# A change to a kernel

A Trainium2 kernel in Tile. Each change is traced through the code before it is run; then its result is given, and at the end why.

## The inputs

From the reference program:

~~~python
D_MODEL = 1024
BATCH = 1
SEQ = 1024
DEPTH = 1
CHUNK = 64
N_META = 16
BLOCK = math.gcd(N_META, CHUNK)
N_MIXERS = 2
N_LAYERS_A = (DEPTH + N_MIXERS - 1) // N_MIXERS
N_LAYERS_B = DEPTH // N_MIXERS
EPS = 1e-6
D_FF = 2816
A_HEADS = 8
A_DK = D_MODEL // 2 // A_HEADS
A_DV = D_MODEL // A_HEADS
A_CONV = 4
A_QK = A_HEADS * A_DK
A_V = A_HEADS * A_DV
A_COLS = 2 * A_QK + 2 * A_V + 2 * A_HEADS
B_HEADS = 8
B_DK = 128
B_DV = D_MODEL // B_HEADS
B_F = B_HEADS * B_DK
B_I = B_HEADS * B_DV
B_COLS = 2 * B_F + 2 * B_I
kernel_name = 'hybrid_mlstm_hgrn2_macaron_trunk'
_drawn_inputs = setup_inputs
def setup_inputs(seed: int = 0) -> dict:
    key = jax.random.key(seed)
    ks = jax.random.split(key, 16)
    f32 = jnp.float32
    x = jax.random.normal(ks[0], (BATCH, SEQ, D_MODEL), f32)
    meta_tokens = jax.random.normal(ks[1], (N_META, D_MODEL), f32)
    norm_gains = 1.0 + 0.1 * jax.random.normal(ks[2], (DEPTH, 6, D_MODEL), f32)
    ffn_w_in = jax.random.normal(ks[3], (DEPTH, 2, D_MODEL, 2 * D_FF), f32) * D_MODEL ** -0.5
    ffn_w_out = jax.random.normal(ks[4], (DEPTH, 2, D_FF, D_MODEL), f32) * D_FF ** -0.5
    a_w_in = jax.random.normal(ks[5], (N_LAYERS_A, D_MODEL, A_COLS), f32) * D_MODEL ** -0.5
    a_conv_w = jax.random.normal(ks[6], (N_LAYERS_A, A_CONV, 2 * A_QK), f32) * A_CONV ** -0.5
    a_conv_b = 0.01 * jax.random.normal(ks[7], (N_LAYERS_A, 2 * A_QK), f32)
    i_bias = 0.1 * jax.random.normal(ks[8], (N_LAYERS_A, A_HEADS), f32)
    f_bias_a = jnp.linspace(3.0, 6.0, A_HEADS, dtype=f32)[None, :] + 0.1 * jax.random.normal(ks[9], (N_LAYERS_A, A_HEADS), f32)
    a_gate_b = jnp.concatenate([i_bias, f_bias_a], axis=-1)
    a_w_out = jax.random.normal(ks[10], (N_LAYERS_A, A_V, D_MODEL), f32) * A_V ** -0.5
    b_w_in = jax.random.normal(ks[11], (N_LAYERS_B, D_MODEL, B_COLS), f32) * D_MODEL ** -0.5
    b_f_bias = 0.1 * jax.random.normal(ks[12], (N_LAYERS_B, B_F), f32)
    b_lb_raw = 0.5 * jax.random.normal(ks[13], (DEPTH, B_F), f32)
    b_g_norm = 1.0 + 0.1 * jax.random.normal(ks[14], (N_LAYERS_B, B_I), f32)
    b_w_out = jax.random.normal(ks[15], (N_LAYERS_B, B_I, D_MODEL), f32) * B_I ** -0.5
    return {'x': x, 'meta_tokens': meta_tokens, 'norm_gains': norm_gains, 'ffn_w_in': ffn_w_in,
            'ffn_w_out': ffn_w_out, 'a_w_in': a_w_in, 'a_conv_w': a_conv_w, 'a_conv_b': a_conv_b,
            'a_gate_b': a_gate_b, 'a_w_out': a_w_out, 'b_w_in': b_w_in, 'b_f_bias': b_f_bias,
            'b_lb_raw': b_lb_raw, 'b_g_norm': b_g_norm, 'b_w_out': b_w_out}
def setup_inputs(seed=0):
    import zlib
    import numpy as np
    out = dict(_drawn_inputs(seed))
    spreads = {}
    factors = {'a_conv_b': 3.946}
    for name, (base, spread) in spreads.items():
        noise = np.random.default_rng([zlib.crc32(name.encode()), seed]).standard_normal(out[name].shape)
        drawn = base * np.exp(spread * noise) if base else spread * noise
        out[name] = __import__('jax').numpy.asarray(drawn.astype(out[name].dtype))
    for name, factor in factors.items():
        out[name] = (out[name] * factor).astype(out[name].dtype)
    return out
~~~

## The kernel

This version passes the check below. Parts that the changes do not touch are left out, as marked.

~~~python
from collections import deque
from contextlib import ExitStack
import numpy as np
import concourse.bass as bass
import concourse.tile as tile
from concourse import mybir
from concourse._compat import with_exitstack
F32 = mybir.dt.float32
F32R = mybir.dt.float32r
BF16 = mybir.dt.bfloat16
I32 = mybir.dt.int32
AF = mybir.ActivationFunctionType
ALU = mybir.AluOpType
PSUM = bass.MemoryType.PSUM
DRAM = bass.MemoryType.DRAM
P = 128
KT = 8
D = 1024
NF = 22
NMETA = 16
T = 1040
HEADS = 8
# ... lines 23 to 28 stand in the diff
        self.i, self.n, self.meta, self.s0 = i, n, meta, s0
        self.subs = [(0, n)] if n <= 512 else [(0, n // 2), (n // 2, n - n // 2)]
    def part(self, s0, n):
        return Half(self.i, n, 0, self.s0 + s0)
@with_exitstack
def trunk(ctx: ExitStack, tc: tile.TileContext, xa, xb, w1, w2, wqk, wv, wog, wo, par, cst, out):
    nc = tc.nc
# ... lines 36 to 62 stand in the diff
    h2 = [dram.tile([P, KT, 512], F32, name=f"h2_{h.i}") for h in halves]
    vd = dram.tile([9, P, D], F32, name="vd")
# ... lines 65 to 84 stand in the diff
                    break
                except StopIteration:
                    tasks.popleft()
# ... lines 88 to 114 stand in the diff
        if done < n:
            w.append((done, n - done, n - 128))
        return w
    def rstd(src, n, scale, name, ret, fast=False, r=None, by_pool=0):
        acc = tmp(f"{name}_acc")
        for k in range(KT):
            if k == 0:
                act.square(acc[:, :n], src(k))
            else:
                sq = tmp(f"{name}_sq{k}")
                act.square(sq[:, :n], src(k))
                (vec if fast and k >= by_pool else pool).tensor_tensor(acc[:, :n], acc[:, :n], sq[:, :n], ALU.add)
# ... lines 127 to 133 left out
        ps = small.tile([P, 512], F32, name=f"{name}_ms", tag="ps")
        for j, (_, _, w0) in enumerate(win):
# ... lines 136 to 143 left out
        for _ in range(3):
# ... lines 145 to 149 left out
        for _ in range(1 if fast else 3):
# ... lines 151 to 153 left out
        for j in range(0, nw, 4):
            pb = small.tile([P, 512], F32, name=f"{name}_rb{j}", tag="ps")
            part = win[j : j + 4]
            for jj, (t0, m, w0) in enumerate(part):
                pe.matmul(
                    pb[:, jj * 128 : jj * 128 + m],
                    lhsT=y[:, j + jj : j + jj + 1].to_broadcast([P, P]),
                    rhs=ident[:, t0 - w0 : t0 - w0 + m],
                    start=True,
                    stop=True,
                )
            a, b = part[0][0], part[-1][0] + part[-1][1]
            act.copy(r[:, a:b], pb[:, : b - a])
        ret.append(r)
        yield
# ... lines 169 to 204 stand in the diff
        yield from rstd(lambda k: rs[:, k, b.s0 : e], n, scale, name, ret, fast)
        r = ret[0]
        for k in range(KT):
            y = rs[:, k, b.s0 : e]
            if fast:
                act.activation(y, y, AF.Copy, scale=gains[:, gi, k : k + 1])
        for k in (0, 1, 2, 3, 4, 7, 5, 6) if fast else range(KT):
            y = rs[:, k, b.s0 : e]
            if fast:
                (pool if k == 7 else vec).tensor_tensor(y, y, r[:, :n], ALU.mult)
            else:
                vec.scalar_tensor_tensor(y, y, gains[:, gi, k : k + 1], r[:, :n], ALU.mult, ALU.mult)
            (pool if not fast or k in (0, 2, 7) else vec).tensor_tensor(y, y, res(k), ALU.add)
            if not fast:
                queue.dma_start(out[b.i, :, k, b.s0 : e], y)
            elif k in (1, 3, 5, 6):
                j = k - k % 2
# ... lines 222 to 375 stand in the diff
            for c in range(0, n, 512):
                m = min(512, n - c)
                f = tmp(f"{name}_f")
                sp.dma_start(f[:p, :m], cst[:p, c0 + c : c0 + c + m])
                act.copy(t[:, c : c + m], f[:p, :m])
            return t
        idb = const("idb", 0, [P, P], BF16)
        mask = const("mask", 128, [P, P], BF16)
        selflat = const("sel", 256, [40, HEADS, P], F32R)
        sel = selflat.rearrange("p (h c) -> p h c", c=P)
        state = mc.tile([P, 4, 130], F32, name="state")
        halo = mc.tile([P, KT, 4], F32, name="halo")
        va = mc.tile([P, HEADS, 130], F32, name="va")
        pool.memset(va[:, :, 128:130], 1.0)
        mext = mc.tile([8, 530], F32, name="mext")
        mlast = mc.tile([8, 1], F32, name="mlast")
        pool.memset(mlast, 0.0)
        NM = mc.tile([40, 528], F32R, name="nm")
        WI = mc.tile([40, 512], F32R, name="wi")
        AE = mc.tile([40, 528], F32, name="ae")
        z40 = tmp("z40")
        pool.memset(z40[:40, :528], 0.0)
        act.copy(NM, z40[:40, :528])
        act.copy(WI, z40[:40, :512])
        pool.memset(AE, 0.0)
        pool.memset(halo, 0.0)
        def fm(h, name, every=2):
            w = next_w()
            ps = big.tile([P, 1024], F32, name=f"{name}_ps", tag="big")
            for k in range(KT):
                for pi, (wp_, xp_) in enumerate(PASSES):
# ... lines 407 to 413 stand in the diff
                        )
                if k % every == every - 1:
                    tick()
            return ps
        def psv(h, ps, p0=0, p1=P):
            if h.n > 512:
                return ps[p0:p1].rearrange("p (s c) -> p s c", s=2)[:, :, : h.n // 2]
# ... lines 421 to 423 left out
        def gates(h, gt, ps_of):
# ... lines 425 to 428 left out
            def part(j):
                return w[:, 40 * j : 40 * j + 8 * nc_].rearrange("p (c g) -> p c g", g=8)
# ... lines 431 to 469 left out
            prev = mext[:, o : o + 512].rearrange("p (c t) -> p c t", t=P)[:, :, 0:1].to_broadcast([8, 4, P])
# ... lines 471 to 476 left out
        def keys_queries(h):
            n = h.n
            for c in (4, 5, 6, 7, 0, 1, 2, 3):
# ... lines 480 to 484 left out
                ac = tmp("zacc")
                vec.tensor_scalar(
                    ac[:, :n], zc[:, 3 : 3 + n], convw[:, 3, c : c + 1], convb[:, c : c + 1], ALU.mult, ALU.add
                )
                for j in range(3):
                    vec.scalar_tensor_tensor(
                        ac[:, :n], zc[:, j : j + n], convw[:, j, c : c + 1], ac[:, :n], ALU.mult, ALU.add
                    )
                act.activation(R[h.i][:, c, :], ac[:, :n], AF.Silu)
        def values(h, parts):
# ... lines 495 to 501 stand in the diff
                    ps = small.tile([P, 512], F32, name="pv", tag="ps")
                    for k in range(KT):
                        for pi, (wp_, xp_) in enumerate(PASSES):
# ... lines 505 to 511 stand in the diff
                        if k % 4 == 3:
                            tick()
                    vt = tmp("vt")
                    act.copy(vt[:L, :VW], ps[:L, :VW])
                    sp.dma_start(vd[ci, :L, g * VW - 16 + v0 : (g + 1) * VW - 16], vt[:L, v0:VW])
                    if g == 0:
                        if not got:
                            gates_t = tmp("gates_t")
                            pool.memset(gates_t[:, :200], 0.0)
                        gt = gates_t[:, 40 * len(got) : 40 * len(got) + 40]
                        vec.tensor_copy(gt[:L, 0:8], vt[:L, 0:8])
                        vec.tensor_copy(gt[:L, 32:40], vt[:L, 8:16])
                        got.append((t0, L))
                if g == 0:
                    tasks.appendleft(gates(h, gates_t, got))
        def out_gates(h):
            n = h.n
            for c in range(KT):
                ps = fm(h, f"wog{h.i}_{c}")
                e = tmp("oge")
                act.activation(sbv(h, e[:, :n]), psv(h, ps), AF.Sigmoid)
                sp.dma_start(
                    ogd[4 * h.i : 4 * h.i + 4, :, c].rearrange("c p t -> p c t"),
                    e[:, h.meta : n].rearrange("p (c t) -> p c t", t=P),
                )
        def scan_chunk(h, c):
            meta = c < 0
            L = NMETA if meta else P
            t0 = 0 if meta else h.meta + c * P
            ci = 0 if meta else 1 + 4 * h.i + c
            qk = R[h.i]
            sp.dma_start(va[:L, :, 0:128], vd[ci, :L].rearrange("t (h v) -> t h v", h=HEADS))
            ps = small.tile([P, 512], F32, name="pat", tag="ps")
            pe.transpose(ps[:L, 0:40], AE[:, t0 : t0 + L], ident[:40, :40])
            at = mp.tile([P, 40], F32, name="at", tag="at")
            vec.tensor_copy(at[:L], ps[:L, 0:40])
            ps = small.tile([P, 512], F32, name="pkt", tag="ps")
            for j in range(4):
                pe.transpose(ps[:L, j * P : (j + 1) * P], qk[:, 4 + j, t0 : t0 + L], ident)
            kw = mp.tile([P, HEADS, DK], F32, name="kw", tag="kw", bufs=1)
            kwf = kw.rearrange("p h d -> p (h d)")
            act.copy(kwf[:L], ps[:L])
            yield
            if meta:
                pd = small.tile([P, 512], F32, name="pdm", tag="ps")
# ... lines 557 to 563 stand in the diff
                act.activation(wm[:L], wm[:L], AF.Exp)
                vec.tensor_tensor(kw[:L], kw[:L], wm[:L].unsqueeze(2).to_broadcast([L, HEADS, DK]), ALU.mult)
                yield
            else:
                o = c * P
                pw = small.tile([P, 512], F32, name="pw", tag="ps")
                for j in range(4):
# ... lines 571 to 573 left out
                qs = mp.tile([P, 4, P], F32, name="qs", tag="qs", bufs=1)
# ... lines 575 to 579 left out
                for g in range(2):
                    pd = small.tile([P, 512], F32, name="pdd", tag="ps")
# ... lines 582 to 604 left out
                for g, j0, G in ((0, 0, 3), (1, 0, 3), (0, 3, 1), (1, 3, 1)):
                    r0 = g * DK
                    pn = small.tile([P, 512], F32, name="pn", tag="ps")
                    hs = slice(2 * j0 + g, 2 * (j0 + G - 1) + g + 1, 2)
# ... lines 609 to 624 left out
            for j0 in (0, 3):
                pu = small.tile([P, 512], F32, name="pu_", tag="ps")
                js = range(j0, min(j0 + 3, 4))
                for j in js:
                    for e in range(2):
                        pe.matmul(pu[e * DK : (e + 1) * DK, (j - j0) * 129 : (j - j0 + 1) * 129],
                                  lhsT=kw[:L, 2 * j + e], rhs=va[:L, 2 * j + e, 0:129], start=True, stop=True)
                for j in js:
                    src = pu[:, (j - j0) * 129 : (j - j0 + 1) * 129]
                    if meta:
                        vec.tensor_copy(state[:, j, 0:129], src)
                    else:
                        vec.scalar_tensor_tensor(state[:, j, 0:129], state[:, j, 0:129], dec[:, j : j + 1], src,
                                                 ALU.mult, ALU.add)
            yield
            if meta:
                return
            og = wr.tile([P, KT, P], F32, name="og", tag="raw")
            sp.dma_start(og, ogd[4 * h.i + c])
            for g in range(2):
                py = small.tile([P, 512], F32, name="py", tag="ps")
                for hh in range(4):
                    pe.transpose(py[:, hh * P : (hh + 1) * P], yt[:, 4 * g + hh], ident)
                t = tmp("yo")
                tv = t[:, :512].rearrange("p (j t) -> p j t", j=4)
                vec.tensor_tensor(tv, py.rearrange("p (j t) -> p j t", j=4), og[:, 4 * g : 4 * g + 4], ALU.mult)
                split_to(xh[h.i][:, 0, 4 * g : 4 * g + 4, c * P : (c + 1) * P],
                         xh[h.i][:, 1, 4 * g : 4 * g + 4, c * P : (c + 1) * P], tv)
# ... lines 653 to 667 stand in the diff
        out_gates(A)
        finish()
# ... lines 670 to 722 stand in the diff
    xt = x.reshape(T, KT, P).transpose(2, 1, 0)
    def tiles(w):
# ... lines 725 to 731 stand in the diff
    par = np.zeros((P, 104), np.float32)
    par[:, 0:48] = f["norm_gains"][0].reshape(6, KT, P).transpose(2, 0, 1).reshape(P, 48)
    par[:, 48:80] = f["a_conv_w"][0].reshape(4, KT, P).transpose(2, 0, 1).reshape(P, 32)
    par[:, 80:88] = f["a_conv_b"][0].reshape(KT, P).T
    par[:, 88:104] = f["a_gate_b"][0]
    cst = np.zeros((P, 1280 + 1056), np.float32)
    cst[:, 0:128] = np.eye(P)
    cst[:, 128:256] = np.where(np.arange(P)[:, None] <= np.arange(P)[None, :], 0.0, -1e30)
    for h in range(8):
        cst[[h, 32 + h], 256 + h * P : 256 + (h + 1) * P] = 1.0
    cst[0:8, 1280:] = 1.0
# ... lines 743 to 745 left out
        "xa": xt[:, :, :528], "xb": xt[:, :, 528:], "w1": w1, "w2": w2, "wqk": tiles(wa[:, 0:1024]), "wv": wv,
        "wog": tiles(wa[:, 2048:3072]), "wo": tiles(f["a_w_out"][0]), "par": par, "cst": cst,
    }
def kernel(**inputs):
# ... lines 750 to 753 left out
    args = [nc.dram_tensor(k, a.shape, mybir.dt.from_np(a.dtype), kind="ExternalInput").ap() for k, a in arrays.items()]
    args.append(nc.dram_tensor("out", (2, P, KT, 512), F32, kind="ExternalOutput").ap())
# ... lines 756 to 760 left out
~~~

## The check

Each version is built for the chip and then run in the instruction-level simulator with its race detector on. The run must end, and the outputs must be finite and agree with the reference within bounds. A version can fail by a data race, a semaphore race, a deadlock, NaN or inf, wrong values, a read of memory that it has not written, or a refusal by the build. The simulator fills memory that was never written with NaN and refuses most reads of bytes that still belong to an earlier tile. Tile gives a tile its slot at its first write; tiles of one tag take their slots in the order in which the code first writes them, while other ready work may be reordered; a deadlock over slots is found when the kernel is built.

## Change 1, to the kernel above

~~~diff
--- before.py
+++ after.py
@@ -23,6 +23,7 @@
 DK = 64
 EPS = 1e-6
 VW = 260
+SL = 520
 PASSES = ((0, 0), (0, 1), (1, 0))
 class Half:
     def __init__(self, i, n, meta=0, s0=0):
@@ -36,27 +37,28 @@
     vec, act, pool, pe, sp = nc.vector, nc.scalar, nc.gpsimd, nc.tensor, nc.sync
     cp = ctx.enter_context(tc.tile_pool(name="cp", bufs=1))
     slab = ctx.enter_context(tc.tile_pool(name="slab", bufs=1))
-    wr = ctx.enter_context(tc.tile_pool(name="wr", bufs=3))
-    ws = ctx.enter_context(tc.tile_pool(name="ws", bufs=4))
-    tp = ctx.enter_context(tc.tile_pool(name="tp", bufs=6))
+    wr = ctx.enter_context(tc.tile_pool(name="wr", bufs=4))
+    wc = ctx.enter_context(tc.tile_pool(name="wc", bufs=9))
+    tp = ctx.enter_context(tc.tile_pool(name="tp", bufs=8))
     st = ctx.enter_context(tc.tile_pool(name="st", bufs=2))
     big = ctx.enter_context(tc.tile_pool(name="big", bufs=2, space=PSUM))
     small = ctx.enter_context(tc.tile_pool(name="small", bufs=4, space=PSUM))
     dram = ctx.enter_context(tc.tile_pool(name="dram", bufs=1, space=DRAM))
+    def stage(name, side, bufs=1):
+        es = ExitStack()
+        return es, es.enter_context(tc.tile_pool(name=name, bufs=bufs, side=side, reuse_waits="tile"))
     A, B = Half(0, 528, NMETA), Half(1, 512, 0)
+    C, E = Half(0, 512), Half(1, 512)
     halves = [A, B]
-    hin = [xa, xb]
-    xh = [slab.tile([P, 2, KT, h.n], F32R, name=f"xh{h.i}") for h in halves]
     R = [slab.tile([P, KT, h.n], F32, name=f"r{h.i}") for h in halves]
-    def load_x(b, src, ks=range(0, KT, 2)):
-        for k in ks:
-            sp.dma_start(R[b.i][:, k : k + 2], src[:, k : k + 2])
+    xh = [None, None]
     pk = cp.tile([P, 104], F32, name="pk")
     gains = pk[:, 0:48].rearrange("p (i k) -> p i k", k=KT)
     convw = pk[:, 48:80].rearrange("p (j k) -> p j k", k=KT)
     convb = pk[:, 80:88]
     ident = cp.tile([P, P], F32, name="ident")
     ones = cp.tile([P, 1], F32, name="ones")
+    rn = [cp.tile([P, h.n], F32, name=f"rn{h.i}") for h in halves]
     vec.memset(ones, 1.0)
     act.activation(cp.tile([P, 1], F32, name="table"), ones, AF.Silu)
     h1 = [dram.tile([P, KT, 512], F32, name=f"h1_{h.i}") for h in halves]
@@ -65,20 +67,9 @@
     ogd = dram.tile([8, P, KT, P], F32, name="ogd")
     def tmp(name):
         return tp.tile([P, 532], F32, name=name, tag="tmp")
-    def load_w(src, name, wpool, rpool, pieces=1, **kw):
-        n = src.shape[-1]
-        raw = rpool.tile([P, 4 * VW], F32, name=f"{name}_raw", tag="raw")[:, :n]
-        w = wpool.tile([P, 2, n], F32R, name=name, tag="w", **kw)
-        for c in range(0, n, n // pieces):
-            c = slice(c, c + n // pieces)
-            sp.dma_start(raw[:, c], src[..., c])
-            act.copy(w[:, 0, c], raw[:, c])
-            vec.tensor_tensor(w[:, 1, c], raw[:, c], w[:, 0, c].bitcast(F32), ALU.subtract)
-        return w
     tasks = deque()
-    rate = [1]
     def tick(n=1):
-        for _ in range(n * rate[0]):
+        for _ in range(n):
             while tasks:
                 try:
                     next(tasks[0])
@@ -88,27 +79,106 @@
     def finish():
         while tasks:
             tick()
-    FB, F1, FT, FE = 16, 4, 16, 19
-    order = []
-    def ffn_order(li, first, joint, last):
-        return [(w1[li, f, :, j], f"w1_{li}_{f}_{j}") for f in (*first, *joint, *last) for j in range(2)]
+    def split_w(src, name):
+        n = src.shape[-1]
+        t = wc.tile([P, 2, SL], F32R, name=name, tag="w")
+        act.copy(t[:, 0, :n], src)
+        vec.tensor_tensor(t[:, 1, :n], src, t[:, 0, :n].bitcast(F32), ALU.subtract)
+        return t
+    def raw_w(src, name):
+        t = wr.tile([P, 2 * SL], F32, name=f"{name}_raw", tag="raw")[:, : src.shape[-1]]
+        sp.dma_start(t, src)
+        return t
+    class Plain:
+        raws = 1
+        def __init__(self, src, name):
+            self.src, self.name = src, name
+            n = src.shape[-1]
+            m = SL if n == 2 * SL else 512
+            self.cuts = [(c, min(c + m, n)) for c in range(0, n, m)]
+            self.slots = len(self.cuts)
+        def fetch(self):
+            self.raw = raw_w(self.src, self.name)
+        def prep(self):
+            return [split_w(self.raw[:, a:b], f"{self.name}_{a}") for a, b in self.cuts]
+        frees = 1
+    class Pair:
+        def __init__(self, li, f, tag, sums):
+            self.li, self.f, self.name, self.sums = li, f, f"w1{tag}_{li}_{f}", sums
+            self.s = None
+        def fetch(self):
+            self.g, self.u = (raw_w(w1[self.li, self.f, :, j], f"{self.name}_{j}") for j in range(2))
+        def part(self, i):
+            g, u = self.g, self.u
+            if i in (0, 1):
+                return g[:, 512 * i : 512 * i + 512]
+            if i == 3:
+                return u[:, 512:1024]
+            if self.s is None:
+                self.s = s = [self.sums.tile([P, 512], F32, name=f"{self.name}_s{j}", tag=f"s{j}") for j in range(4)]
+                pool.tensor_tensor(s[0], u[:, 0:512], u[:, 512:1024], ALU.add)
+                pool.tensor_tensor(s[1], s[0], g[:, 0:512], ALU.subtract)
+                pool.tensor_tensor(s[3], g[:, 512:1024], s[1], ALU.subtract)
+                pool.tensor_tensor(s[2], g[:, 0:512], u[:, 0:512], ALU.subtract)
+            return self.s[{4: 0, 5: 1, 6: 2, 2: 3}[i]]
+    class Product:
+        slots = 1
+        def __init__(self, pair, i):
+            self.pair, self.i = pair, i
+            self.raws = 2 if i == 0 else 0
+            self.frees = 2 if i == 3 else 0
+        def fetch(self):
+            if self.i == 0:
+                self.pair.fetch()
+        def prep(self):
+            return [split_w(self.pair.part(self.i), f"{self.pair.name}_p{self.i}")]
+    AHEAD, RAWS = 8, 4
+    order, fetched, ready = deque(), deque(), deque()
+    held = [0, 0]
+    def fetch():
+        while order and held[0] + order[0].raws <= RAWS:
+            e = order.popleft()
+            e.fetch()
+            held[0] += e.raws
+            fetched.append(e)
+    def next_w():
+        while True:
+            fetch()
+            if not fetched or (ready and held[1] + fetched[0].slots > AHEAD):
+                break
+            e = fetched.popleft()
+            ready.append((e.prep(), e.slots))
+            held[0] -= e.frees
+            held[1] += e.slots
+        w, n = ready.popleft()
+        held[1] -= n
+        return w
+    def first_phase_order(li, fs, tag, sums):
+        prev = None
+        for f in fs:
+            pair = Pair(li, f, tag, sums)
+            order.extend(Product(pair, i) for i in (0, 1, 4))
+            if prev:
+                order.append(Product(prev, 3))
+            order.extend(Product(pair, i) for i in (5, 2, 6))
+            prev = pair
+        order.append(Product(prev, 3))
+    def second_phase_order(li, fs, tag):
+        c = slice(fs[0] * P, (fs[-1] + 1) * P)
+        order.extend(Plain(w2[li, d, :, c], f"w2{tag}_{li}_{fs[0]}_{d}") for d in range(KT))
+    GROUPS = [range(0, 6), range(6, 12), range(12, 17), range(17, 22)]
+    def ffn_order(li, tag, sums, again=False):
+        for g in GROUPS:
+            first_phase_order(li, g, tag, sums)
+            second_phase_order(li, g, tag)
+        if again:
+            second_phase_order(li, GROUPS[-1], f"{tag}x")
     def qkv_order(i):
-        return [(wqk[c], f"wqk{i}_{c}") for c in (4, 5, 6, 7, 0, 1, 2, 3)]
+        order.extend(Plain(wqk[c], f"wqk{i}_{c}") for c in (4, 5, 6, 7, 0, 1, 2, 3))
     def v_order(i, parts):
-        return [(wv[g, j], f"wv{i}_{g}_{j}") for g in parts for j in range(2)]
+        order.extend(Plain(wv[g, j], f"wv{i}_{g}_{j}") for g in parts for j in range(2))
     def sq_order(w, nm):
-        return [(w[c], f"{nm}_{c}") for c in range(KT)]
-    order += ffn_order(0, [*range(F1), *range(F1)], range(F1, FT), [*range(FT, NF), *range(FT, NF)])
-    order += v_order(0, range(4)) + qkv_order(0) + sq_order(wog, "wog0")
-    order += qkv_order(1) + v_order(1, (1, 2)) + sq_order(wo, "wo0") + v_order(1, (0, 3)) + sq_order(wog, "wog1")
-    order += ffn_order(1, [*range(FB), *range(FB)], range(FB, FT), [*range(FT, NF), *range(FT, NF), *range(FE, NF)])
-    loaded = deque()
-    ahead = [0]
-    def next_w(pieces=1):
-        while order and len(loaded) < 1 + ahead[0]:
-            src, name = order.pop(0)
-            loaded.append(load_w(src, name, ws, wr, pieces))
-        return loaded.popleft()
+        order.extend(Plain(w[c], f"{nm}_{c}") for c in range(KT))
     def windows(n):
         w = [(t, 128, t) for t in range(0, n - 127, 128)]
         done = len(w) * 128
@@ -169,36 +239,59 @@
     def split_to(dst_hi, dst_lo, src):
         act.copy(dst_hi, src)
         vec.tensor_tensor(dst_lo, src, dst_hi.bitcast(F32), ALU.subtract)
-    def pre_norm(b, gi, name, fast=False):
-        ret = []
-        n, e = b.n, b.s0 + b.n
-        yield from rstd(lambda k: R[b.i][:, k, b.s0 : e], n, 1.0, name, ret, fast)
-        r = ret[0]
+    def split_x(b, gi, dst, name):
+        n, r = b.n, rn[b.i]
         for k in range(KT):
             t = tmp(f"{name}_x{k}")
-            vec.scalar_tensor_tensor(
-                t[:, :n], R[b.i][:, k, b.s0 : e], gains[:, gi, k : k + 1], r[:, :n], ALU.mult, ALU.mult
-            )
-            split_to(xh[b.i][:, 0, k, b.s0 : e], xh[b.i][:, 1, k, b.s0 : e], t[:, :n])
-            yield
-    def post_norm(b, gi, scale, res, name):
+            vec.scalar_tensor_tensor(t[:, :n], R[b.i][:, k, :n], gains[:, gi, k : k + 1], r[:, :n], ALU.mult, ALU.mult)
+            split_to(dst[:, 0, k, :n], dst[:, 1, k, :n], t[:, :n])
+            yield
+    def combine_x(b, gi, dst, name, fast=False):
+        n, r, m = b.n, rn[b.i], b.n // 2
+        eng = vec if fast else pool
+        for k in range(4):
+            q = []
+            for j in (k, k + 4):
+                t = tmp(f"{name}_x{j}")
+                vec.scalar_tensor_tensor(
+                    t[:, :n], R[b.i][:, j, :n], gains[:, gi, j : j + 1], r[:, :n], ALU.mult, ALU.mult)
+                q.append(t)
+            (b11, b12), (b21, b22) = ((t[:, :m], t[:, m:n]) for t in q)
+            ta, tb = tmp(f"{name}_ta{k}"), tmp(f"{name}_tb{k}")
+            t1, t2, t3, t4 = ta[:, :m], ta[:, m:n], tb[:, :m], tb[:, m:n]
+            eng.tensor_tensor(t1, b12, b11, ALU.subtract)
+            eng.tensor_tensor(t2, b22, t1, ALU.subtract)
+            pool.tensor_tensor(t3, b22, b12, ALU.subtract)
+            pool.tensor_tensor(t4, b21, t2, ALU.subtract)
+            def put(s, c, src):
+                o = dst[:, :, k, s : s + c, :m]
+                v = src.rearrange("p (s t) -> p s t", s=c)
+                split_to(o[:, 0], o[:, 1], v)
+            put(0, 1, b11)
+            put(1, 2, q[1][:, :n])
+            yield
+            put(3, 2, ta[:, :n])
+            yield
+            put(5, 2, tb[:, :n])
+            yield
+    def post_norm(b, gi, scale, res, name, fast=False):
         rs, n = R[b.i], b.n
         ret = []
-        yield from rstd(lambda k: rs[:, k, :n], n, scale, name, ret)
+        yield from rstd(lambda k: rs[:, k, :n], n, scale, name, ret, fast)
         r = ret[0]
         for k in range(KT):
             h0 = tmp(f"{name}_h{k}")
             sp.dma_start(h0[:, :n], res[:, k, :n])
             t = tmp(f"{name}_t{k}")
             vec.scalar_tensor_tensor(t[:, :n], rs[:, k, :n], gains[:, gi, k : k + 1], r[:, :n], ALU.mult, ALU.mult)
-            pool.tensor_tensor(rs[:, k, :n], t[:, :n], h0[:, :n], ALU.add)
-            yield
-    def chain(b, gi, scale, res, spill, name):
-        yield from post_norm(b, gi, scale, res, name)
+            (vec if fast and k % 2 else pool).tensor_tensor(rs[:, k, :n], t[:, :n], h0[:, :n], ALU.add)
+            yield
+    def chain(b, gi, scale, res, spill, name, fast=False):
+        yield from post_norm(b, gi, scale, res, name, fast)
         m = min(b.n, 512)
         for k in range(0, KT, 2):
             sp.dma_start(spill[b.i][:, k : k + 2], R[b.i][:, k : k + 2, b.n - m : b.n])
-        yield from pre_norm(b, gi + 1, f"{name}p")
+        yield from rstd(lambda k: R[b.i][:, k, : b.n], b.n, 1.0, f"{name}p", [], fast, rn[b.i])
     def last_norm(b, gi, scale, res, name, fast, queue=None):
         rs, n, e = R[b.i], b.n, b.s0 + b.n
         ret = []
@@ -222,154 +315,132 @@
                 (act if k % 4 == 1 else sp).dma_start(
                     out[b.i, :, j : j + 2, b.s0 : e], rs[:, j : j + 2, b.s0 : e])
             yield
-    class Ffn:
-        def __init__(self, li):
-            self.li = li
-            self.w2 = 2
-            self.pend = None
-            self.seen = [set(), set()]
-            self.scale = {}
-        def weights(self, f, tag):
-            return [next_w(), next_w(), (f, tag)]
-        @staticmethod
-        def shaped(t, n):
-            return t[:, :n].rearrange("p (s c) -> p s c", s=2) if n > 512 else t[:, :n]
-        def unit(self, w, b):
-            self.gate(w, b, self.products(w, b))
-        def products(self, w, b, both=False):
-            n, subs = b.n, b.subs
-            x = xh[b.i]
-            if n > 512:
-                pg = big.tile([P, 1024], F32, name="pg", tag="big")
-                pu = big.tile([P, 1024], F32, name="pu", tag="big")
-                bank = [[q[:, s * 512 : s * 512 + m] for s, (_, m) in enumerate(subs)] for q in (pg, pu)]
-                m = subs[0][1]
-                view = [q.rearrange("p (s c) -> p s c", s=2)[:, :, :m] for q in (pg, pu)]
-            else:
-                pg = big.tile([P, 1024], F32, name="pgu", tag="big")
-                bank = [[pg[:, :n]], [pg[:, 512 : 512 + n]]]
-                view = [pg[:, :n], pg[:, 512 : 512 + n]]
-            for i in range(2 * KT):
-                j, k = (i // 2 % 2, i // 4 * 2 + i % 2) if both else divmod(i, KT)
+    def first_phase(b, fs, X, keep):
+        m = b.n // 2
+        n = b.n
+        done = []
+        def product(dst, x, first):
+            w = next_w()[0]
+            for k in range(4):
                 for pi, (wp_, xp_) in enumerate(PASSES):
-                    for s, (s0, m) in enumerate(subs):
+                    pe.matmul(
+                        dst,
+                        lhsT=w[:, wp_, k * P : (k + 1) * P],
+                        rhs=X[:, xp_, k, x, :m],
+                        start=(first and k == 0 and pi == 0),
+                        stop=(k == 3 and pi == 2),
+                        skip_group_check=True,
+                    )
+                if k % 2:
+                    tick()
+        def close(f, a, g, u):
+            product(a, 6, False)
+            vec.tensor_tensor(g[:, :m], g[:, :m], a, ALU.mult)
+            vec.tensor_tensor(g[:, m:n], g[:, m:n], u[:, m:n], ALU.mult)
+            ac = keep.tile([P, 2, n], F32R, name=f"ac{b.i}_{f}", tag="ac")
+            split_to(ac[:, 0], ac[:, 1], g[:, :n])
+            done.append(ac)
+        prev = None
+        for f in fs:
+            q = big.tile([P, 1024], F32, name="pgu", tag="big")
+            a, c = q[:, :m], q[:, 512 : 512 + m]
+            p2 = small.tile([P, 512], F32, name="pp2", tag="ps")[:, :m]
+            t, u, g = tmp("p15"), tmp("u2"), tmp("sg")
+            product(a, 0, True)
+            act.copy(t[:, :m], a)
+            product(p2, 1, True)
+            product(c, 3, True)
+            act.copy(t[:, m:n], c)
+            vec.tensor_tensor(g[:, :m], t[:, :m], p2, ALU.add)
+            if prev:
+                close(*prev)
+            product(a, 4, False)
+            act.copy(u[:, :m], a)
+            product(c, 2, False)
+            vec.tensor_tensor(g[:, m:n], u[:, :m], c, ALU.add)
+            act.activation(g[:, :n], g[:, :n], AF.Silu)
+            product(a, 5, False)
+            vec.tensor_tensor(u[:, m:n], t[:, m:n], a, ALU.add)
+            prev = (f, a, g, u)
+        close(*prev)
+        return done
+    def second_phase(b, acs, first, each=None):
+        for d in range(KT):
+            w = next_w()
+            ps = [small.tile([P, 512], F32, name="pd", tag="ps")[:, :m] for _, m in b.subs]
+            for i, a in enumerate(acs):
+                for pi, (wp_, xp_) in enumerate(PASSES):
+                    for q, (s0, m) in zip(ps, b.subs):
                         pe.matmul(
-                            bank[j][s],
-                            lhsT=w[j][:, wp_, k * P : (k + 1) * P],
-                            rhs=x[:, xp_, k, b.s0 + s0 : b.s0 + s0 + m],
-                            start=(k == 0 and pi == 0),
-                            stop=(k == KT - 1 and pi == 2),
+                            q,
+                            lhsT=w[i // 4][:, wp_, i % 4 * P : (i % 4 + 1) * P],
+                            rhs=a[:, xp_, b.s0 + s0 : b.s0 + s0 + m],
+                            start=(i == 0 and pi == 0),
+                            stop=(i == len(acs) - 1 and pi == 2),
                         )
                 if i % 2:
                     tick()
-            return view
-        def gate(self, w, b, view):
-            n = b.n
-            sg = tmp("sg")
-            s = self.shaped(sg, n)
-            r = self.scale.get(b.i)
-            if r is None:
-                act.activation(s, view[0], AF.Silu)
-                vec.tensor_tensor(s, s, view[1], ALU.mult)
-            else:
-                vec.tensor_tensor(s, view[0], self.shaped(r, n), ALU.mult)
-                act.activation(sg[:, :n], sg[:, :n], AF.Silu)
-                vec.tensor_tensor(s, s, view[1], ALU.mult)
-                vec.tensor_tensor(sg[:, :n], sg[:, :n], r[:, :n], ALU.mult)
-            a = self.fp.tile([P, 2, n], F32R, name="ac", tag=f"ac{b.i}")
-            split_to(a[:, 0], a[:, 1], sg[:, :n])
-            if isinstance(w[2], tuple):
-                f, tag = w[2]
-                w[2] = load_w(w2[self.li, f], f"w2_{self.li}_{tag}_{f}", self.fp, wr, bufs=self.w2)
-            self.down()
-            self.pend = (b, a, w[2])
-        def down(self, each=None):
-            if self.pend is None:
-                return
-            b, a, w = self.pend
-            self.pend = None
-            first = b.s0 not in self.seen[b.i]
-            self.seen[b.i] |= set(range(b.s0, b.s0 + b.n))
-            for d in range(KT):
-                for s0, m in b.subs:
-                    ps = small.tile([P, 512], F32, name="pd", tag="ps")
-                    for pi, (wp_, xp_) in enumerate(PASSES):
-                        pe.matmul(
-                            ps[:, :m],
-                            lhsT=w[:, wp_, d * P : (d + 1) * P],
-                            rhs=a[:, xp_, s0 : s0 + m],
-                            start=(pi == 0),
-                            stop=(pi == 2),
-                        )
-                    dst = R[b.i][:, d, b.s0 + s0 : b.s0 + s0 + m]
-                    if first:
-                        vec.tensor_copy(dst, ps[:, :m])
-                    else:
-                        vec.tensor_tensor(dst, dst, ps[:, :m], ALU.add)
-                if each is not None:
-                    next(each)
-        def run(self, fs, hs, tag):
-            for f in fs:
-                w = self.weights(f, tag)
-                for h in hs:
-                    self.unit(w, h)
-    ffa = Ffn(0)
-    with tc.tile_pool(name="fpa", bufs=2) as fp:
-        ffa.fp = fp
-        sp.dma_start(pk, par)
-        load_x(A, xa, (0,))
-        w0 = [next_w(2), next_w()]
-        load_x(A, xa, (2, 4, 6))
-        sp.dma_start(ident, cst[:, 0:128])
-        for k in range(KT):
-            x, g = R[0][:, k], gains[:, 0, k : k + 1]
-            act.activation(xh[0][:, 0, k], x, AF.Copy, scale=g)
-            vec.scalar_tensor_tensor(xh[0][:, 1, k], x, g, xh[0][:, 0, k].bitcast(F32), ALU.mult, ALU.subtract)
-        rA = fp.tile([P, 528], F32, name="rA", bufs=1)
-        rt = []
-        tasks.append(rstd(lambda k: R[0][:, k], A.n, 1.0, "n00", rt, True, rA, 4))
-        ffa.scale[0] = rA
-        ahead[0] = 2
-        rate[0] = 3
-        w1_ = ffa.weights(1, "a")
-        load_x(B, xb)
-        held = []
-        for q in ffa.products(w0, A, True):
-            c = tmp("held")
-            act.copy(ffa.shaped(c, A.n), q)
-            held.append(ffa.shaped(c, A.n))
-        q = ffa.products(w1_, A)
+            for q, (s0, m) in zip(ps, b.subs):
+                dst = R[b.i][:, d, b.s0 + s0 : b.s0 + s0 + m]
+                if first:
+                    vec.tensor_copy(dst, q)
+                else:
+                    vec.tensor_tensor(dst, dst, q, ALU.add)
+            if each is not None:
+                next(each)
+    def run_groups(b, X, keep, before_last):
+        for i, fs in enumerate(GROUPS):
+            acs = first_phase(b, fs, X, keep)
+            if i == len(GROUPS) - 1:
+                before_last()
+            second_phase(b, acs, i == 0)
+    def x_tile(p, n):
+        return p.tile([P, 2, 4, 7, n // 2], F32R, name="x7")
+    es_x, px = stage("px0", "left")
+    es_f, pf = stage("pf0", "right")
+    es_k, pa = stage("pa0", "right", 7)
+    X = x_tile(px, A.n)
+    sp.dma_start(pk, par)
+    for k in range(0, KT, 2):
+        sp.dma_start(R[0][:, k : k + 2], xa[:, k : k + 2])
+    sp.dma_start(ident, cst[:, 0:128])
+    ffn_order(0, "a", pf)
+    fetch()
+    ffn_order(0, "b", pf)
+    order_b = None
+    for _ in rstd(lambda k: R[0][:, k], A.n, 1.0, "n00", [], True, rn[0], 2):
+        pass
+    for k in range(0, KT, 2):
+        sp.dma_start(R[1][:, k : k + 2], xb[:, k : k + 2])
+    for _ in combine_x(A, 0, X, "n00", True):
+        pass
+    tasks.append(rstd(lambda k: R[1][:, k], B.n, 1.0, "n01", [], False, rn[1]))
+    run_groups(A, X, pa, lambda: tasks.append(combine_x(B, 0, X, "n01")))
+    finish()
+    tasks.append(chain(A, 1, 0.5, xa, h1, "ca0"))
+    mixer = {}
+    def to_mixer():
         finish()
-        rate[0] = 1
-        ffa.gate([*w0, (0, "a")], A, held)
-        ffa.gate(w1_, A, q)
-        tasks.append(pre_norm(B, 0, "n0_1"))
-        ffa.run(range(2, F1), [A], "a")
-        finish()
-        def scale_x():
-            for k in range(KT):
-                hi, lo = xh[0][:, 0, k], xh[0][:, 1, k]
-                t = tmp(f"xs{k}")
-                pool.tensor_tensor(t[:, : A.n], hi.bitcast(F32), lo.bitcast(F32), ALU.add)
-                vec.tensor_tensor(t[:, : A.n], t[:, : A.n], rA, ALU.mult)
-                split_to(hi, lo, t[:, : A.n])
-                yield
-                yield
-        tasks.append(scale_x())
-        ffa.run(range(F1), [B], "b")
-        finish()
-        ffa.scale.clear()
-        ffa.run(range(F1, FT), [A, B], "j")
-        ffa.run(range(FT, NF), [A], "a")
-        ffa.down()
-        tasks.append(chain(A, 1, 0.5, xa, h1, "ca0"))
-        ffa.run(range(FT, NF), [B], "b")
-        ffa.down()
-        finish()
-    tasks.append(chain(B, 1, 0.5, xb, h1, "ca1"))
-    with ExitStack() as mx:
-        mc = mx.enter_context(tc.tile_pool(name="mc", bufs=1))
-        mp = mx.enter_context(tc.tile_pool(name="mp", bufs=2))
+        es_x.close()
+        mixer["xa"] = stage("pxa", "left")
+        xh[0] = mixer["xa"][1].tile([P, 2, KT, A.n], F32R, name="xh0")
+        tasks.append(split_x(A, 2, xh[0], "ca0"))
+    v_order(0, range(4)), qkv_order(0), sq_order(wog, "wog0")
+    qkv_order(1), v_order(1, range(4)), sq_order(wog, "wog1")
+    sq_order(wo, "wo0"), sq_order(wo, "wo1")
+    run_groups(B, X, pa, to_mixer)
+    finish()
+    es_k.close()
+    es_f.close()
+    es_b, pxb = stage("pxb", "right")
+    xh[1] = pxb.tile([P, 2, KT, B.n], F32R, name="xh1")
+    def chain_b():
+        yield from chain(B, 1, 0.5, xb, h1, "ca1")
+        yield from split_x(B, 2, xh[1], "ca1")
+    tasks.append(chain_b())
+    es_mc, mc = stage("mc", "left")
+    es_mp, mp = stage("mp", "left", 2)
+    if True:
         def const(name, c0, shape, dt):
             p, n = shape[0], int(np.prod(shape[1:]))
             t = mc.tile([p, n], dt, name=name)
@@ -407,7 +478,7 @@
                     for s, (s0, m) in enumerate(h.subs):
                         pe.matmul(
                             ps[:, s * 512 : s * 512 + m],
-                            lhsT=w[:, wp_, k * P : (k + 1) * P],
+                            lhsT=w[k // 4][:, wp_, k % 4 * P : (k % 4 + 1) * P],
                             rhs=xh[h.i][:, xp_, k, s0 : s0 + m],
                             start=(k == 0 and pi == 0),
                             stop=(k == KT - 1 and pi == 2),
@@ -495,7 +566,7 @@
             toks = ([(0, 0, NMETA)] if h.meta else []) + [
                 (1 + 4 * h.i + c, h.meta + c * P, P) for c in range(4)]
             for g in parts:
-                w = [next_w(), next_w()]
+                w = next_w() + next_w()
                 got = []
                 v0 = 16 if g == 0 else 0
                 for ci, t0, L in toks:
@@ -505,7 +576,7 @@
                             pe.matmul(
                                 ps[:L, :VW],
                                 lhsT=xh[h.i][:, xp_, k, t0 : t0 + L],
-                                rhs=w[k // 4][:, wp_, (k % 4) * VW : (k % 4 + 1) * VW],
+                                rhs=w[k // 2][:, wp_, k % 2 * VW : (k % 2 + 1) * VW],
                                 start=(k == 0 and pi == 0),
                                 stop=(k == KT - 1 and pi == 2),
                             )
@@ -557,7 +628,7 @@
                 for h8 in range(HEADS):
                     pe.matmul(pd[:L, 2 * h8 : 2 * h8 + 2], lhsT=sel[:, h8, :L], rhs=NM[:, L - 2 : L],
                               start=True, stop=True)
-                wm = mp.tile([P, HEADS], F32, name="wm", tag="wm")
+                wm = mp.tile([P, HEADS], F32, name="wm", tag="wm", bufs=1)
                 vec.tensor_tensor(
                     wm[:L].unsqueeze(2), pd[:L, 0:16].rearrange("p (h two) -> p h two", two=2)[:, :, 1:2],
                     at[:L, 0:8].unsqueeze(2), ALU.add)
@@ -653,15 +724,15 @@
                 yield
         def mixer_out(h):
             for d in range(KT):
-                w = next_w() if h.i == 0 else load_w(wo[d], f"wo{h.i}_{d}", ws, wr)
+                w = next_w()
                 ps = big.tile([P, 1024], F32, name="po", tag="big")
                 for k in range(KT):
                     for pi, (wp_, xp_) in enumerate(PASSES):
-                        pe.matmul(ps[:, :512], lhsT=w[:, wp_, k * P : (k + 1) * P],
+                        pe.matmul(ps[:, :512], lhsT=w[k // 4][:, wp_, k % 4 * P : (k % 4 + 1) * P],
                                   rhs=xh[h.i][:, xp_, k, 0:512],
                                   start=(k == 0 and pi == 0), stop=(k == KT - 1 and pi == 2))
                     if k % 2:
-                        yield
+                        tick()
                 vec.tensor_copy(R[h.i][:, d, :512], ps[:, :512])
         values(A, range(4))
         keys_queries(A)
@@ -670,53 +741,61 @@
         for c in range(-1, 4):
             tasks.append(scan_chunk(A, c))
         keys_queries(B)
-        values(B, (1, 2))
+        values(B, range(4))
         finish()
-        for _ in mixer_out(A):
-            pass
-        tasks.append(chain(Half(0, 512), 3, 1.0, h1[0], h2, "cm0"))
-        values(B, (0, 3))
+        for c in range(4):
+            tasks.append(scan_chunk(B, c))
         out_gates(B)
+        mixer_out(A)
         finish()
-        ffb = Ffn(1)
-        C, E = Half(0, 512), Half(1, 512)
-        with tc.tile_pool(name="fpb", bufs=2) as fp:
-            ffb.fp = fp
-            ffb.w2 = 1
-            for c in range(4):
-                tasks.append(scan_chunk(B, c))
-            tasks.append(mixer_out(B))
-            tasks.append(chain(E, 3, 1.0, h1[1], h2, "cm1"))
-            ffb.run(range(FB), [C], "a")
-            ffb.down()
-            finish()
-    with tc.tile_pool(name="fpc", bufs=2) as fp:
-        ffb.fp = fp
-        ffb.w2 = 2
-        ffb.run(range(FB), [E], "b")
-        ffb.run(range(FB, FT), [C, E], "j")
-        ffb.run(range(FT, NF), [C], "a")
-        ffb.down()
-        def resid(k):
-            t = tmp(f"cb0_h{k}")
-            sp.dma_start(t[:, :512], h2[0][:, k])
-            return t[:, :512]
-        tasks.append(last_norm(C, 5, 0.5, resid, "cb0", False, pool))
-        ffb.run(range(FT, FE), [E], "b")
+    es_mp.close()
+    es_mc.close()
+    mixer["xa"][0].close()
+    es_x, px = stage("px1", "left")
+    X = x_tile(px, C.n)
+    def chain_c():
+        yield from chain(C, 3, 1.0, h1[0], h2, "cm0", True)
+        yield from combine_x(C, 4, X, "cm0", True)
+    tasks.append(chain_c())
+    es_f, pf = stage("pf1", "left")
+    ffn_order(1, "a", pf)
+    ffn_order(1, "b", pf, True)
+    mixer_out(B)
+    finish()
+    es_b.close()
+    es_k, pa = stage("pa1", "right", 7)
+    tasks.append(chain(E, 3, 1.0, h1[1], h2, "cm1"))
+    def to_e():
         finish()
+        tasks.append(combine_x(E, 4, X, "cm1"))
+    run_groups(C, X, pa, to_e)
+    finish()
+    def resid(k):
+        t = tmp(f"cb0_h{k}")
+        sp.dma_start(t[:, :512], h2[0][:, k])
+        return t[:, :512]
+    def end_c():
+        yield from last_norm(C, 5, 0.5, resid, "cb0", False, pool)
         for k in range(0, KT, 2):
             pool.dma_start(R[0][:, k : k + 2, :512], h2[1][:, k : k + 2])
-        E0, E1 = E.part(0, 256), E.part(256, 256)
-        ends = [last_norm(q, 5, 0.5, lambda k, q=q: R[0][:, k, q.s0 : q.s0 + 256], f"cb1{q.s0}", q is E1, sp)
-                for q in (E0, E1)]
-        ffb.run(range(FE, NF), [E0], "c")
-        ffb.down()
-        tasks.append(ends[0])
-        ffb.run(range(FE, NF), [E1], "d")
-        finish()
-        ffb.down(ends[1])
-        for _ in ends[1]:
-            pass
+    tasks.append(end_c())
+    E0, E1 = E.part(0, 256), E.part(256, 256)
+    ends = [last_norm(q, 5, 0.5, lambda k, q=q: R[0][:, k, q.s0 : q.s0 + 256], f"cb1{q.s0}", q is E1, sp)
+            for q in (E0, E1)]
+    for i, fs in enumerate(GROUPS):
+        acs = first_phase(E, fs, X, pa)
+        if i < len(GROUPS) - 1:
+            second_phase(E, acs, i == 0)
+    finish()
+    second_phase(E0, acs, False)
+    tasks.append(ends[0])
+    second_phase(E1, acs, False, ends[1])
+    finish()
+    for _ in ends[1]:
+        pass
+    es_k.close()
+    es_f.close()
+    es_x.close()
 def _layout(inputs):
     f = {k: np.asarray(inputs[k]) for k in inputs}
     x = np.concatenate([f["meta_tokens"], f["x"][0]], 0)
@@ -725,7 +804,7 @@
         c = w.shape[1] // P
         return w.reshape(KT, P, c, P).transpose(2, 1, 0, 3).reshape(c, P, KT * P)
     w1 = f["ffn_w_in"][0].reshape(2, KT, P, 2, NF, P).transpose(0, 4, 2, 3, 1, 5).reshape(2, NF, P, 2, D)
-    w2 = f["ffn_w_out"][0].reshape(2, NF, P, D)
+    w2 = f["ffn_w_out"][0].reshape(2, NF, P, KT, P).transpose(0, 3, 2, 1, 4).reshape(2, KT, P, NF * P)
     wa = f["a_w_in"][0]
     wv = np.concatenate([wa[:, 3072:3088], wa[:, 1024:2048]], 1)
     wv = wv.reshape(2, 4, P, 4, VW).transpose(3, 0, 2, 1, 4).reshape(4, 2, P, 4 * VW)
~~~

### Trace

1. Hunks in order.
- New `SL = 520`.
- Pools: `wr` goes to 4 raw slots, `wc` to 9 slots of [P,2,520], `tp` to 8. `stage` opens left and right pools, and `rn` is persistent.
- `load_w` is replaced by `fetch`/`prep`/`next_w` with counters `held`, `AHEAD = 8` and `RAWS = 4`.
- Norms: `split_x`, `combine_x`, `fast` flags.
- The FFN becomes seven products per pair (`first_phase`), plus `second_phase` accumulating 5 or 6 column blocks in tag `ps`.
- Mixer weight indices become `k // 4` and `k // 2`, `wm` becomes single-buffered, and `mixer_out` now ticks.
- The mixer sequence changes: B's scan tasks are appended before `out_gates(B)`.
- The tail of layer 1 and the `w2` layout change.

2. Is the seven-product algebra right? Let g0, g1, u0, u1 be the weight halves. `s[0]`=u0+u1, `s[1]`=s0-g0, `s[3]`=g1-s1, `s[2]`=g0-u0. X slots hold b11, b21, b22, t1=b12-b11, t2=b22-t1, t3=b22-b12, t4=b21-t2.
- Weight order 0, 1, 4, (prev 3), 5, 2, 6 meets x slots 0, 1, 3, (6), 4, 2, 5.
- C11 = g0·b11 + g1·b21. C12 = a + S2·T2 + (S1·T1 + S4·b22). C22 adds S3·T3 and P5. C21 is a plus u1·(b21-t2), which is minus P4.
- All four match Winograd's form, and `g` pairs gate with up correctly.

3. Do the PSUM bits hold? `a` and `c` start at 0 and 512 fp32, so they are separate banks, and `p2` is a third. Each opens once with `first`. Later products use start=False on the same columns (264 or 256), where the bits are set. PSUM rules in the Trainium skill allow a synchronised partial read. `close(*prev)` writes the other `big` tile's bank. Each vector op has at most one PSUM input. These accesses are legal.

4. Weight order. Group 0 has six products sets and then eight `Plain` w2 pieces of 768 columns, cut 512+256, so `i // 4` and `i % 4` reach i=5. Groups of 5 are cut 512+128. The new layout [2,KT,P,NF*P] puts column f*128+c for output block d, which is the lhsT wanted. For `wv`, 1040 splits at 520, two `VW` blocks each, and the four tiles fit `k // 2`. Mixer order v0, qkv0, wog0, qkv1, v1, wog1, wo0, wo1 equals the call order. Layer 1's extra last w2 pass serves E0 and E1.

5. Raw slots in a pair: two pairs take 4. `Product(prev, 3)` drops two before the third pair is fetched. Tags s0..s3 are rewritten at the next pair's product 4, after the previous 5, 2 and 6 were prepared. No cycle.

6. Space. Visible persistent bytes: cp about 5152, R 33280, raw 16640, wc 37440, tmp about 17150, in all about 109660. FFN 0 adds X 59136, sums 8192 and ac 7*4224=29568, giving about 206560 of about 212,800. At `pf1`: 57344+8192+32768 added gives about 207970, leaving about 4,850, from which the small `st` tiles come. The `st` lines are left out; they hold short statistics, and nothing shown exceeds the limit. Part of `mp` is also left out.

7. Pool closings. `to_mixer` calls `finish()` and closes px0 after the last `first_phase` of B, so every reader of X is already traced. `xh[0]` takes 33792 bytes. Left order xa, mc, mp is closed in reverse; right order pf0, pa0 likewise. Nothing dangling.

8. Can `wc` or `wr` lock? In `values`, two pops leave 4 popped tiles and 6 ready, 10 tiles for 9 slots. The tenth write waits on the first popped tile's readers. Its raw stays held while `held[0]` counts it free, so the newest raw write waits too, and an `og` traced after it waits behind it. `yo` then waits on `og`, and later `vt` tiles stand behind `yo` in tag `tmp`. With `pv` and `py` banks filling the four `ps` slots, this could close a cycle if A's `og` falls in an early token chunk of `values(B)`. Where it falls depends on yields in lines left out. This stays a possibility, not a demonstrated cycle.

9. Who writes `ogd[4:8]` before it is read? The writer is `sp.dma_start(ogd[4 * h.i : 4 * h.i + 4, :, c]...)` in `out_gates`, one column block c per trip, after `fm` returns. The reader is `sp.dma_start(og, ogd[4 * h.i + c])`, which takes all eight blocks. Before the change `out_gates(B)` and `finish()` preceded B's scan tasks. Now `finish()` empties the queue, four `scan_chunk(B, c)` are appended, and only then `out_gates(B)` begins.

10. Run it by hand. `fm` ticks at k=1, 3, 5, 7. Trip c=0 gives four ticks, all on B's scan chunk 0, since the queue was empty. Then ogd[4:8,:,0] is written. Trip c=3 ends at tick 16 and writes block 3. Block 7 is written after tick 32. For a clean read, chunk 0 must not reach `og` in 32 ticks. Printed yields before `og` are one after `kwf` and one after `pu`; the rest lie in left-out lines, around a loop of two g trips and one of four (g, j0) trips. One yield per such trip makes about eight or nine in all. Reaching 32 would need far more than that structure suggests.

11. Could tracking repair it? Dependencies follow program order: a read traced first makes the later write wait for it, never the reverse. `ogd` is a DRAM tile from the `dram` pool, and A's gates wrote only ogd[0:4]. So at about tick 9 to 12, `og` for chunk 0 reads ogd[4] with blocks from 2 or 3 up never written. The following product `py * og` feeds `xh[1]`, R[1] and the output.

12. The rest. `mixer_out(A)` uses `xh[0]`, complete by the earlier `finish()`. `chain_c` touches R[0] while `mixer_out(B)` writes R[1]. `combine_x` holds four tmps against eight slots. E0/E1 column ranges 0:256 and 256:512 are disjoint. These close.

13. Weighing: the early read of `ogd[4 + c]` occurs on every schedule, because it is fixed by trace order. The slot cycle of step 8 would come earlier, at build, but is only possible. The unwritten bytes may be reported as NaN, yet the cause is a read of memory nobody has written. Forecast: the build completes and the simulator meets the never-written read of B's output gates.

Verdict before the run: it reads memory that it has not written, or goes out of bounds (chance of passing: 6 in 100).

### Result

The version deadlocked.

~~~text
DeadlockException: Deadlock detected!
Tile wog1_6_512_12511 (needed by I-12512, InstTensorCopy from kernel.py::85) is waiting for a slot of tag 'w' of pool 'wc' (bufs=9); all of that tag's slots are held by wog1_2_0_12104, wog1_2_512_12107, wog1_3_0_12224, wog1_3_512_12227, wog1_4_0_12317, wog1_4_512_12320, wog1_5_0_12417, wog1_5_512_12420, wog1_6_0_12508.
Tile og_12432 (needed by I-12433, InstDMACopy from kernel.py::714) is waiting for a slot of tag 'raw' of pool 'wr' (bufs=4); all of that tag's slots are held by wo0_0_raw_12323, wo0_1_raw_12423, wog1_6_raw_12110, wog1_7_raw_12230.
Tile pat_12702 (needed by I-12703, InstMatmult from kernel.py::616) is waiting for a slot of tag 'ps' of pool 'small' (bufs=4); all of that tag's slots are held by py_12434, py_12449, py_12659, py_12674.
If the tiles on a line above must be live at the same time, raise bufs= for their tag or give some of them another tag.
  line 835, in kernel: with tile.TileContext(nc) as tc:
~~~

## Trying a fix

`og_12432` waits for a `raw` slot; `wog1_6_raw_12110` holds one until `wog1_6_512_12511` gets a `w` slot, and `wog1_2_0_12104` holds one of those. That tile is freed by the `fm` matmuls of trip 2, which read `xh[1]`. `og_12432` lies in that trip, after two of eight k steps. Its `split_to` writes `xh[1]` from `yo`, so the remaining matmuls wait for `og`: a cycle. The change set this off by appending B's scan tasks before `out_gates(B)`. Besides locking, that mixes scan output into the gates' input, and reads `ogd` too early (step 9). The patch traces `out_gates(B)` whole before any B scan. More `raw` or `w` slots would leave both misreads. B's scan can still overlap `mixer_out(A)`, which reads only `xh[0]`.

~~~diff
--- before.py
+++ after.py
@@ -744,7 +744,7 @@
         values(B, range(4))
         finish()
+        out_gates(B)
         for c in range(4):
             tasks.append(scan_chunk(B, c))
-        out_gates(B)
         mixer_out(A)
         finish()
~~~

All gate matmuls now precede the scan's writes to `xh[1]`, and every block of `ogd[4:8]` precedes its read. The weight order is unchanged. The new risk is `og` sharing `raw` with `wo0` and `wo1`: the last `og` waits for the split of `wo1_3`, traced in `mixer_out(B)`, which needs only slots freed by `wo0_7`. That closes no cycle. Faults in layer 1 or in values, hidden until now by the deadlock, remain possible. Chance of passing: 69 in 100.

The patched version passed the check.

The patched version passes, so the deadlock is gone and nothing behind it fails this check; it was not run on a chip. The patch cures the fault, because the gates finish with `xh[1]` and fill `ogd[4:8]` first. It gives up the overlap of B's scan with `out_gates(B)` and keeps that with `mixer_out(A)`. The forecast's `wo1_3` for the last `og` rests on a tick count through left-out yields. Giving the scan's result its own tile would open the ring elsewhere, but not mend the early `ogd` read.

## Why change 1 failed

The rule is that a slot wait must not depend on a release that itself waits for the requester. It follows from Tile's ordering by program order and its finite slots: `held[0]` never counts `og`, though `og` shares `raw` with the weights. A second rule, for the early `ogd` read and for the scan's writes to `xh[1]`, is that a write must be traced before the read that needs it, and a read before the write that replaces its data. In the passing kernel before the change, `finish()` stood between `out_gates(B)` and B's scan.

On a chip. The build stops while the instructions are being ordered, so no program exists and nothing reaches a chip.

The trace in hindsight. Step 8 found the `raw` and `wc` mechanism but placed it at "A's `og`" in `values(B)`, called it only possible, and never applied it to B's `og`. Step 11 put that load at about tick 9 to 12, inside `out_gates(B)`, where weight raws already fill `RAWS`.

No step asked who writes `xh[1]` while `fm` still reads it. Step 12 checked only `xh[0]`. The two lines to set side by side are `rhs=xh[h.i][:, xp_, k, s0 : s0 + m]` and `split_to(xh[h.i][:, 0, 4 * g : 4 * g + 4, ...`.

Step 13 forecast that the build completes and ranked the unwritten `ogd` read first, though a slot cycle stops the build before any simulation. That read does stand in the failing code, which never ran; the patched version lacks it, since `out_gates(B)` is traced whole before B's scan.

To carry over. When a task queue is moved to run beside a producer loop, list every buffer both touch and every slot the task takes outside the prefetch counter. Then check that each read of a shared buffer is traced after the write it needs and before the write that replaces it, and that no release which such a slot waits for depends in turn on the task itself.
